# A change to a kernel

A Trainium2 kernel in Tile. Each change is traced through the code before it is run; then its result is given, and at the end why.

## The inputs

From the reference program:

~~~python
D_MODEL = 1024
BATCH = 1
SEQ = 256
DEPTH = 1
D_MIX = D_MODEL
D_POOL = D_MIX // 2
D_ATTN = D_MIX - D_POOL
POOL_WINDOWS = (2, 4, 8, 16)
N_POOL_GROUPS = len(POOL_WINDOWS)
POOL_GROUP_DIM = D_POOL // N_POOL_GROUPS
HEAD_DIM = 64
N_HEADS = D_ATTN // HEAD_DIM
DILATION_PAIRS = ((128, 1), (512, 4), (2048, 16))
Q_BLOCK = 128
D_PROJ_IN = D_POOL + 3 * D_ATTN
D_FF = 2816
N_MOD = 9
EPS = 1e-6
kernel_name = "hybrid_pool_dilated_attn_macaron_block"
_drawn_inputs = setup_inputs
def setup_inputs(seed: int = 0) -> dict:
    key = jax.random.key(seed)
    ks = jax.random.split(key, 20)
    f32 = jnp.float32
    L, D = DEPTH, D_MODEL
    def nrm(k, shape, fan_in, mult=1.0):
        return jax.random.normal(k, shape, f32) * (mult * fan_in ** -0.5)
    def gain(k, shape):
        return 1.0 + 0.05 * jax.random.normal(k, shape, f32)
    return {
        "x": jax.random.normal(ks[0], (BATCH, SEQ, D), f32),
        "c": jax.random.normal(ks[1], (BATCH, D), f32),
        "w_ada": nrm(ks[2], (L, D, N_MOD * D), D, 0.5),
        "b_ada": 0.02 * jax.random.normal(ks[3], (L, N_MOD * D), f32),
        "g_ffn1": gain(ks[4], (L, D)),
        "w1_gate": nrm(ks[5], (L, D, D_FF), D),
        "w1_up": nrm(ks[6], (L, D, D_FF), D),
        "w1_down": nrm(ks[7], (L, D_FF, D), D_FF),
        "g_mix": gain(ks[8], (L, D)),
        "w_in": nrm(ks[9], (L, D, D_PROJ_IN), D),
        "w_pool": nrm(ks[10], (L, N_POOL_GROUPS, POOL_GROUP_DIM, POOL_GROUP_DIM), POOL_GROUP_DIM),
        "pool_scale": gain(ks[11], (L, D_POOL)),
        "w_out": nrm(ks[12], (L, D_MIX, D), D_MIX),
        "g_ffn2": gain(ks[13], (L, D)),
        "w2_gate": nrm(ks[14], (L, D, D_FF), D),
        "w2_up": nrm(ks[15], (L, D, D_FF), D),
        "w2_down": nrm(ks[16], (L, D_FF, D), D_FF),
        "g_final": gain(ks[17], (D,)),
    }
def setup_inputs(seed=0):
    import zlib
    import numpy as np
    out = dict(_drawn_inputs(seed))
    spreads = {}
    factors = {'b_ada': 2.884, 'g_ffn1': 7.643, 'g_mix': 5.079, 'pool_scale': 5.448, 'g_ffn2': 7.552}
    for name, (base, spread) in spreads.items():
        noise = np.random.default_rng([zlib.crc32(name.encode()), seed]).standard_normal(out[name].shape)
        drawn = base * np.exp(spread * noise) if base else spread * noise
        out[name] = jnp.asarray(drawn.astype(out[name].dtype))
    for name, factor in factors.items():
        out[name] = (out[name] * factor).astype(out[name].dtype)
    return out
~~~

## The kernel

This version passes the check below.

~~~python
from contextlib import ExitStack, contextmanager
import numpy as np
import concourse.bass as bass
import concourse.tile as tile
from concourse import mybir
from concourse.bass import ts
from concourse.masks import make_identity
from concourse._compat import with_exitstack
F32 = mybir.dt.float32
F32R = mybir.dt.float32r
AF = mybir.ActivationFunctionType
ALU = mybir.AluOpType
P = 128
S = 256
NT = S // P
D = 1024
KD = D // P
DFF = 2816
NCH = DFF // 256
NMOD = 9
HEADS = 8
DH = 64
WINDOWS = (2, 4, 8, 16)
EPS = 1e-6
SH1, SC1, GT1, SH2, SC2, GT2, SH3, SC3, GT3 = range(NMOD)
LEAD = 4
HOLD = 4
AHEAD = 5
URGENT = 400
TURN = 3
TURN1 = 3
TURN2 = 3
AFTER1 = 3
T2 = 3
WOUT = (2, 0, 1, 3)
ADA = -60
EARLY = 0
FIRST = (0, 1, 4, 5, 2, 3)
WF1 = (1, 22)
WMIX = (0, 8)
WLEAD = (0, 4)
RAW = 4
SPIN = (4, 8, 8, 5)
PARTS = 11
PAD = 336
def lead_set(f, j):
    return (0, 1, 2, 3) if f == 1 or j < KD // 2 else (0, 1, 4, 5)
def plan():
    def pairs(m):
        return [("ada", (m * KD + 2 * i, m * KD + 2 * i + 1)) for i in range(KD // 2)]
    def both(sc, sh):
        return [("ada", (sc * KD + j, sh * KD + j)) for j in range(KD)]
    def ffn(f, first):
        units = []
        for ci in range(first, NCH):
            units += [("gu", (f, ci, 0)), ("gu", (f, ci, 1))]
            if 0 < ci < NCH - HOLD + 1:
                units.append(("down", (f, ci - 1)))
        return units + [("down", (f, ci)) for ci in range(NCH - HOLD, NCH)]
    def weave(main, extra, start, stop):
        out, done = [], 0
        for i, u in enumerate(main):
            out.append(u)
            upto = min(max(i + 1 - start, 0), stop - start) * len(extra) // (stop - start)
            out += extra[done:upto]
            done = max(done, upto)
        return out
    order = []
    first, third = both(SC1, SH1), both(SC3, SH3)
    for j in range(KD):
        if j == KD // 2:
            order += [("gu", (0, ci, 0)) for ci in (4, 5)]
        order += [first[j], ("lead", (0, j))]
    f1 = [("gu", (0, ci, 1)) for ci in (2, 3)] + [("down", (0, ci)) for ci in FIRST[:-1]]
    f1 += [u if u != ("down", (0, 5)) else ("down", (0, FIRST[-1])) for u in ffn(0, 6)]
    order += weave(f1, pairs(GT1) + both(SC2, SH2) + pairs(GT2)[:EARLY], *WF1)
    mix = [("win", (ci, h)) for ci in (1, 2, 3, 0) for h in range(2)] + [("wout", i) for i in WOUT]
    order += weave(mix, pairs(GT2)[EARLY:] + third[:KD // 2], *WMIX)
    order += weave([("lead", (1, j)) for j in range(KD)], third[KD // 2:], *WLEAD)
    f2 = ffn(1, LEAD)
    f2 = f2[:2] + [("down", (1, ci)) for ci in range(LEAD - 1)] + f2[2:]
    order += weave(f2, pairs(GT3), 8, len(f2) - 8)
    return order
def pack(inp):
    def f(name):
        return np.asarray(inp[name])
    adaT = f("w_ada")[0].T.reshape(NMOD * KD, P, D)
    gu, down = [], []
    for i in (1, 2):
        g = f(f"w{i}_gate")[0].reshape(KD, P, NCH, 256)
        u = f(f"w{i}_up")[0].reshape(KD, P, NCH, 256)
        gu.append(np.stack([g, u], axis=3))
        down.append(f(f"w{i}_down")[0].reshape(NCH, 2, P, D))
    win = f("w_in")[0].reshape(2, 4, P, 4, 512)
    wout = f("w_out")[0].reshape(4, 2, P, D)
    order = plan()
    w = np.empty((len(order), P, 2048), np.float32)
    for i, (kind, a) in enumerate(order):
        if kind == "ada":
            w[i].reshape(P, 2, D)[:] = adaT[list(a)].transpose(1, 0, 2)
        elif kind == "lead":
            w[i].reshape(P, LEAD, 2, 256)[:] = gu[a[0]][a[1], :, list(lead_set(*a))].transpose(1, 0, 2, 3)
        elif kind == "gu":
            w[i].reshape(P, 4, 2, 256)[:] = gu[a[0]][4 * a[2]:4 * a[2] + 4, :, a[1]].transpose(1, 0, 2, 3)
        elif kind == "down":
            w[i].reshape(P, 2, D)[:] = down[a[0]][a[1]].transpose(1, 0, 2)
        elif kind == "win":
            w[i].reshape(P, 4, 512)[:] = win[a[1], :, :, a[0]].transpose(1, 0, 2)
        else:
            w[i].reshape(P, 2, D)[:] = wout[a].transpose(1, 0, 2)
    vec = np.concatenate([
        f("b_ada")[0].reshape(NMOD * KD, P).T,
        f("g_ffn1")[0].reshape(KD, P).T,
        f("g_mix")[0].reshape(KD, P).T,
        f("g_ffn2")[0].reshape(KD, P).T,
        f("pool_scale")[0].reshape(4, P).T,
    ], axis=1)
    x = f("x")[0].reshape(NT, P, D).transpose(1, 0, 2).reshape(P, NT * D)
    wpool = f("w_pool")[0].transpose(1, 0, 2).reshape(P, 4 * P)
    return {
        "w": w, "vec": np.ascontiguousarray(vec), "x": np.ascontiguousarray(x),
        "c": np.ascontiguousarray(f("c")), "gf": np.ascontiguousarray(f("g_final")).reshape(1, D),
        "wpool": np.ascontiguousarray(wpool), "band": band(), "bias": bias_table(),
    }
def band():
    t = np.arange(S)
    out = np.zeros((P, 4, 2 * P + 16), np.float32)
    for g, win in enumerate(WINDOWS):
        cnt = np.minimum(t + 1, win).astype(np.float64)
        d = t[None, :] - t[:, None]
        b = np.where((d >= 0) & (d < win), 1.0 / cnt[None, :], 0.0) - (d == 0)
        out[:, g, :P + 16] = b[:P, :P + 16]
        out[:, g, P + 16:] = b[P:, P:]
    return out
def bias_table():
    d = P + np.arange(P)[:, None] - np.arange(S)[None, :]
    cnt = (d <= 128).astype(int) + (d % 4 == 0) + (d % 16 == 0)
    ok = (d >= 0) & (cnt > 0)
    out = np.empty((P, HEADS, S), np.float32)
    for h in range(HEADS):
        slope = 2.0 ** -(8.0 * (h + 1) / HEADS)
        out[:, h] = np.where(ok, slope * d - np.log(np.maximum(cnt, 1)), 1e30)
    return out.reshape(P, HEADS * S)
@with_exitstack
def block_kernel(ctx, tc, w, vec, x, c, gf, wpool, bandd, biasd, out):
    nc = tc.nc
    order = plan()
    const = ctx.enter_context(tc.tile_pool(name="const", bufs=1))
    tiny = ctx.enter_context(tc.tile_pool(name="tiny", bufs=2))
    lay = ctx.enter_context(tc.tile_pool(name="lay", bufs=1))
    rawp = ctx.enter_context(tc.tile_pool(name="rawp", bufs=RAW))
    hip = ctx.enter_context(tc.tile_pool(name="hip", bufs=PARTS))
    lop = ctx.enter_context(tc.tile_pool(name="lop", bufs=PARTS))
    npool = ctx.enter_context(tc.tile_pool(name="npool", bufs=3))
    work = ctx.enter_context(tc.tile_pool(name="work", bufs=2))
    dram = ctx.enter_context(tc.tile_pool(name="dram", bufs=1, space=bass.MemoryType.DRAM))
    accp = ctx.enter_context(tc.tile_pool(name="accp", bufs=4, space=bass.MemoryType.PSUM))
    psp = ctx.enter_context(tc.tile_pool(name="psp", bufs=4, space=bass.MemoryType.PSUM))
    mm = nc.tensor.matmul
    urgent = lambda: tc.high_priority(offset=URGENT)
    ffn1_pool = tc.tile_pool(name="ffn1", bufs=1, reuse_waits="tile")
    fp = [ffn1_pool.__enter__()]
    h = const.tile([P, NT * D], F32, name="h")
    cb = const.tile([P, D], F32, name="cb")
    ident = const.tile([P, P], F32, name="ident")
    lay.tile([P, PAD // 4], F32, name="lay")
    crow = work.tile([P, D], F32, name="crow", tag="gt", bufs=1)[0:1, :]
    vecs = const.tile([P, vec.shape[1]], F32, name="vecs")
    nc.sync.dma_start(h[:, 0:D], x[:, 0:D])
    nc.scalar.dma_start(crow, c)
    nc.sync.dma_start(h[:, D:2 * D], x[:, D:2 * D])
    nc.scalar.dma_start(vecs, vec)
    G1, PS = NMOD * KD, NMOD * KD + 3 * KD
    mod = const.tile([P, NMOD * KD], F32, name="mod")
    acol = const.tile([P, 3 * KD], F32, name="acol")
    make_identity(nc, ident)
    gains = const.tile([P, 3 * KD], F32, name="gains")
    mhalf = const.tile([P, 1], F32, name="mhalf")
    nc.gpsimd.memset(mhalf, -0.5)
    deps = const.tile([P, 1], F32, name="deps")
    nc.gpsimd.memset(deps, D * EPS)
    ones = work.tile([KD, P], F32, name="ones", tag="gs", bufs=1)[0:1, :]
    nc.vector.memset(ones, 1.0)
    pos = [0]
    ready = {}
    bulk = []
    queues = {}
    done_mod = set()
    place = {u: i for i, u in enumerate(order)}
    def order_dep(late, early, reason):
        tc.add_manual_dep(late, early.name, mybir.DependencyInfo(
            mybir.DependencyClass.NoSync, mybir.DependencyReason.DATA), reason=reason)
    @contextmanager
    def in_order():
        traced = nc.cur_bb.bb.instructions
        done, last = len(traced), {}
        yield last
        for i in traced[done:]:
            if i.engine in last:
                order_dep(i, last[i.engine], "in order")
            last[i.engine] = i
    def behind(cast, unit, kind):
        units, first = queues.get(cast.ins.engine, ((1e9, 1e9), None))
        if unit >= units[kind]:
            order_dep(cast.ins, first, "casts later")
    def casts_after(firsts, units):
        for f in firsts:
            queues[f.engine] = (units, f)
        for cast in bulk:
            if any(cast[0].ins.engine == f.engine for f in firsts):
                behind(*cast)
    def note(cast, unit, kind):
        bulk.append((cast, unit, kind))
        behind(cast, unit, kind)
    def fetch():
        i = pos[0]
        pos[0] += 1
        kind, a = order[i]
        raw = rawp.tile([P, 2048], F32, name=f"raw{i}", tag="raw")
        nc.sync.dma_start(raw, w[i])
        if kind == "ada":
            with tc.high_priority(offset=ADA if i >= 2 * KD else 0):
                for s, m in enumerate(a):
                    r = raw[:, ts(s, D)]
                    note(nc.vector.tensor_tensor_reduce(
                        r, r, cb, 1.0, vecs[:, m:m + 1], ALU.mult, ALU.add, mod[:, m:m + 1]), i, 1)
                    done_mod.add(m)
            return
        his, los = [], []
        for s in range(2):
            hi = hip.tile([P, 1024], F32R, name=f"hi{i}_{s}", tag="hi")
            lo = lop.tile([P, 1024], F32R, name=f"lo{i}_{s}", tag="lo")
            n = 1024 // (2 if i in (1, 2 * KD - 1) else 1)
            for o in range(0, 1024, n):
                src = raw[:, s * 1024 + o:s * 1024 + o + n]
                note(nc.scalar.copy(hi[:, o:o + n], src), i + s / 2, 0)
                note(nc.vector.tensor_tensor(lo[:, o:o + n], src, hi[:, o:o + n].bitcast(F32), ALU.subtract), i + s / 2, 0)
            his.append(hi)
            los.append(lo)
        ready[(kind, a)] = (his, los)
    def cols(halves, i):
        return halves[i // 2][:, ts(i % 2, 512)]
    def want(kind, a):
        i = place[(kind, a)]
        n = sum(1 for k, _ in order[i + 1:pos[0]] if k != "ada") if pos[0] > i else -1
        while pos[0] < len(order) and n < AHEAD:
            n += order[pos[0]][0] != "ada"
            fetch()
        return ready[(kind, a)]
    def split(hi_ap, lo_ap, src):
        nc.scalar.copy(hi_ap, src)
        nc.vector.tensor_tensor(lo_ap, src, hi_ap.bitcast(F32), ALU.subtract)
    def turn(src, name):
        pt = psp.tile([P, 4, P], F32, name=name, tag="ps")
        for i in range(4):
            nc.tensor.transpose(pt[:, i, :], src[:, ts(i, P)], ident)
        return pt
    def new_n(tag):
        return (npool.tile([P, KD, P], F32R, name=f"nh{tag}", tag="nh"),
                npool.tile([P, KD, P], F32R, name=f"nl{tag}", tag="nl"))
    def norm_rows(t, tag, accs, g, units):
        ss = None
        for b in range(2):
            tmp = work.tile([P, 512], F32, name=f"res{tag}{b}", tag="t2", bufs=T2)
            nc.vector.tensor_tensor(tmp, accs[b], g[:, ts(b, 512)], ALU.mult)
            hs = h[:, t * D + b * 512:t * D + b * 512 + 512]
            nc.vector.tensor_tensor(hs, hs, tmp, ALU.add)
            v = tiny.tile([P, 1], F32, name=f"v{tag}{b}", tag="v")
            nc.vector.tensor_tensor_reduce(tmp, hs, hs, 1.0, D * EPS if ss is None else ss, ALU.mult, ALU.add, v)
            ss = v
        r = tiny.tile([P, 1], F32, name=f"r{tag}", tag="r")
        nc.gpsimd.tensor_tensor(r, ss, mhalf, ALU.pow)
        xs = [work.tile([P, 512], F32, name=f"xs{tag}{b}", tag="t2", bufs=T2) for b in range(2)]
        rows = [nc.scalar.activation(xs[0], h[:, t * D:t * D + 512], AF.Copy, scale=r),
                nc.vector.tensor_scalar(xs[1], h[:, t * D + 512:t * D + D], r, None, ALU.mult)]
        casts_after([i.ins for i in rows], units)
        return xs
    def norm_mod(xs, which, shm, tag, t=None, xT=None):
        nh, nl = new_n(tag)
        with urgent(), in_order():
            for b in range(2):
                pt = turn(xs[b], f"xt{tag}{b}")
                if xT is not None and b == 1:
                    nc.scalar.copy(xT[:, :, ts(t, P)], pt)
                    continue
                n32 = work.tile([P, 4, P], F32, name=f"n32{tag}{b}", tag="t2", bufs=T2)
                for i in range(4):
                    j = 4 * b + i
                    a, s = acol[:, which * KD + j:which * KD + j + 1], mod[:, shm * KD + j:shm * KD + j + 1]
                    nc.scalar.activation(nh[:, j, :], pt[:, i, :], AF.Identity, bias=s, scale=a)
                    nc.scalar.activation(n32[:, i, :], pt[:, i, :], AF.Identity, bias=s, scale=a)
                    if i % 2:
                        nc.vector.tensor_tensor(nl[:, j - 1:j + 1, :], n32[:, i - 1:i + 1, :],
                                                nh[:, j - 1:j + 1, :].bitcast(F32), ALU.subtract)
        return nh, nl
    def scale_cols(which, scm, lo=0, hi=KD):
        assert all(m * KD + j in done_mod for j in range(lo, hi) for m in (scm, scm - 1))
        nc.vector.scalar_tensor_tensor(
            acol[:, which * KD + lo:which * KD + hi], mod[:, scm * KD + lo:scm * KD + hi], 1.0,
            gains[:, which * KD + lo:which * KD + hi], ALU.add, ALU.mult)
    def gate_rows(gtm, factor):
        assert all(gtm * KD + j in done_mod for j in range(KD))
        pt = psp.tile([KD, P], F32, name=f"gp{gtm}", tag="ps")
        nc.tensor.transpose(pt, mod[:, ts(gtm, KD)], ident)
        sb = work.tile([KD, P], F32, name=f"gs{gtm}", tag="gs", bufs=1)
        nc.scalar.activation(sb, pt, AF.Copy, scale=factor)
        d = dram.tile([KD, P], F32, name=f"gd{gtm}", tag=f"gd{gtm}")
        nc.scalar.dma_start(d, sb)
        g = work.tile([P, D], F32, name=f"gt{gtm}", tag="gt", bufs=1)
        nc.scalar.dma_start(g, d.rearrange("(o a) b -> o (a b)", o=1).to_broadcast([P, D]))
        return g
    def gemm(ps, nh, nl, k, whi, wlo, first, last):
        mm(ps, nh[:, k, :], whi, start=first, stop=False)
        mm(ps, nl[:, k, :], whi, start=False, stop=False)
        mm(ps, nh[:, k, :], wlo, start=False, stop=last)
    def ffn_chunk(f, ci, n, t, between={}):
        ps = psp.tile([P, 512], F32, name=f"gu{f}_{ci}_{t}", tag="ps")
        for hf in range(2):
            hi, lo = want("gu", (f, ci, hf))
            for k in range(4):
                if 4 * hf + k in between:
                    between[4 * hf + k]()
                gemm(ps, n[t][0], n[t][1], 4 * hf + k, cols(hi, k), cols(lo, k),
                     hf == 0 and k == 0, hf == 1 and k == 3)
        return ps
    def swiglu(f, ci, t, ps, pr=None):
        with urgent():
            sg = fp[0].tile([P, 256], F32, name=f"sg{f}_{ci}_{t}", tag="sg", bufs=2)
            nc.scalar.activation(sg, ps[:, 0:256], AF.Silu)
            if pr is None:
                pr = fp[0].tile([P, 256], F32, name=f"pr{f}_{ci}_{t}", tag="pr", bufs=4)
            nc.vector.tensor_tensor(pr, sg, ps[:, 256:512], ALU.mult)
        return pr
    def hidden_t(f, ci, t, pr):
        pt = psp.tile([P, 2, P], F32, name=f"ht{f}_{ci}_{t}", tag="ps")
        for i in range(2):
            nc.tensor.transpose(pt[:, i, :], pr[:, ts(i, P)], ident)
        hh = fp[0].tile([P, 2, P], F32R, name=f"hh{f}_{ci}_{t}", tag="hh", bufs=8)
        hl = fp[0].tile([P, 2, P], F32R, name=f"hl{f}_{ci}_{t}", tag="hl", bufs=8)
        with urgent():
            split(hh, hl, pt)
        return hh, hl
    def down(f, ci, t, hid, accs, banks=(0, 1)):
        hi, lo = want("down", (f, ci))
        hh, hl = hid
        for k in range(2):
            first, last = ci == 0 and k == 0, ci == NCH - 1 and k == 1
            for (a, ww, st, sp) in ((hh, hi, first, False), (hl, hi, False, False), (hh, lo, False, last)):
                for b in banks:
                    mm(accs[b], a[:, k, :], cols(ww, 2 * k + b), start=st, stop=sp)
    def new_acc(tag):
        return [[accp.tile([P, 512], F32, name=f"acc{tag}{t}{b}", tag="acc") for b in range(2)] for t in range(NT)]
    def lead_mod(which, scm, j, src, n):
        want("lead", (which // 2, j))
        with urgent():
            scale_cols(which, scm, j, j + 1)
            a, sh = acol[:, which * KD + j:which * KD + j + 1], mod[:, (scm - 1) * KD + j:(scm - 1) * KD + j + 1]
            n32 = work.tile([P, S], F32, name=f"n32l{which}{j}", tag="t2", bufs=T2)
            for t in range(NT):
                nc.scalar.activation(n[t][0][:, j, :], src[:, ts(t, P)], AF.Identity, bias=sh, scale=a)
            ends = [nc.scalar.activation(n32, src, AF.Identity, bias=sh, scale=a)]
            for t in range(NT):
                ends.append(nc.vector.tensor_tensor(n[t][1][:, j, :], n32[:, ts(t, P)], n[t][0][:, j, :].bitcast(F32),
                                                    ALU.subtract))
            if which == 0:
                u = place["lead", (0, j)]
                casts_after([i.ins for i in ends], (u + 0.5, u + 1))
    def lead_step(f, j, n, items, banks, tt=range(NT)):
        hi, lo = want("lead", (f, j))
        passes = ((0, hi), (1, hi), (0, lo))
        end = KD - 1 if f == 1 else KD // 2 - 1
        if j % (end + 1) < end:
            steps = [(p, ci, t) for p in range(3) for ci in items for t in tt]
        else:
            steps = [(p, ci, t) for ci in items for t in tt for p in range(3)]
        for p, ci, t in steps:
            a, ww = passes[p]
            last = j == KD - 1 or (ci, j) in ((2, end), (3, end))
            mm(banks[ci][t], n[t][a][:, j, :], cols(ww, lead_set(f, j).index(ci)), start=j == 0 and p == 0,
               stop=last and p == 2)
    def lead_out(f, banks, chunks):
        prl = [fp[0].tile([P, 4, 256], F32, name=f"prl{f}{b}", tag="prl", bufs=2) for b in range(2)]
        return {ci: [swiglu(f, ci, t, banks[ci][t], prl[i // 2][:, 2 * (i % 2) + t, :]) for t in range(NT)]
                for i, ci in enumerate(chunks)}
    def ffn_rest(f, ci0, n, prev, pci, accs, finish, gate):
        hid = {}
        for ci in range(ci0, NCH):
            ps0 = ffn_chunk(f, ci, n, 0)
            pr0 = swiglu(f, ci, 0, ps0)
            hid[pci] = [hidden_t(f, pci, t, prev[t]) for t in range(NT)]
            ps1 = ffn_chunk(f, ci, n, 1)
            pr1 = swiglu(f, ci, 1, ps1)
            if pci < NCH - HOLD:
                for t in range(NT):
                    down(f, pci, t, hid[pci][t], accs[t])
            prev, pci = [pr0, pr1], ci
            if ci == NCH - 2:
                gate()
        last = range(NCH - HOLD, NCH)
        for ci in last[:-1]:
            down(f, ci, 0, hid[ci][0], accs[0])
        hid[NCH - 1] = [hidden_t(f, NCH - 1, t, prev[t]) for t in range(NT)]
        down(f, NCH - 1, 0, hid[NCH - 1][0], accs[0])
        after = finish(0)
        for banks in ((0, 1),) if f == 0 else ((0,), (1,)):
            for ci in last:
                if after and ci == last[TURN]:
                    after()
                down(f, ci, 1, hid[ci][1], accs[1], banks)
    spin_ps = accp.tile([P, 2 * P], F32, name="spin", tag="acc")
    spin_in = ident.bitcast(mybir.dt.bfloat16)
    def spin(n):
        for _ in range(n):
            mm(spin_ps, spin_in[:, 0:P], spin_in, start=True, stop=True)
    def x_rows(t, b):
        return nc.scalar.activation(xs[t][:, ts(b, 512)], h[:, t * D + b * 512:t * D + b * 512 + 512], AF.Copy, scale=rs[t])
    def x_keep(t, b, pt):
        nc.scalar.copy(xT[b][:, :, ts(t, P)], pt)
    raw = [rawp.tile([P, 2048], F32, name=f"raw{i}", tag="raw") for i in range(2)]
    for r, ww in zip(raw, (w[0], w[1])):
        for s in range(2):
            nc.sync.dma_start(r[:, ts(s, D)], ww[:, ts(s, D)])
    pos[0] = 2
    his = [hip.tile([P, 1024], F32R, name=f"hi1_{s}", tag="hi") for s in range(2)]
    los = [lop.tile([P, 1024], F32R, name=f"lo1_{s}", tag="lo") for s in range(2)]
    ready[order[1]] = (his, los)
    xT = [fp[0].tile([P, 4, S], F32, name=f"xT{b}", tag="prl", bufs=2) for b in range(2)]
    xs, rs, turned = [], [], []
    n1 = [new_n(f"a{t}") for t in range(NT)]
    with in_order() as last:
        spin(SPIN[0])
        for b in range(2):
            pc = psp.tile([P, 512], F32, name=f"pc{b}", tag="ps")
            mm(pc, ones, crow[:, ts(b, 512)], start=True, stop=True)
            nc.scalar.activation(cb[:, ts(b, 512)], pc, AF.Silu)
        for t in range(NT):
            spin(SPIN[1 + t])
            xs.append(hip.tile([P, D], F32, name=f"xs{t}", tag="hi"))
            v = tiny.tile([P, 1], F32, name=f"vx{t}", tag="v")
            ht = h[:, ts(t, D)]
            nc.vector.tensor_tensor_reduce(xs[t], ht, ht, 1.0, D * EPS, ALU.mult, ALU.add, v)
            rs.append(tiny.tile([P, 1], F32, name=f"rx{t}", tag="r"))
            nc.gpsimd.tensor_tensor(rs[t], v, mhalf, ALU.pow)
            x_rows(t, 0)
            turned.append(turn(xs[t][:, 0:512], f"xt{t}0"))
        spin(SPIN[3])
        nc.vector.tensor_scalar(gains, vecs[:, G1:PS], float(D) ** 0.5, None, ALU.mult)
        for s, m in enumerate(order[0][1]):
            r = raw[0][:, ts(s, D)]
            nc.vector.tensor_tensor_reduce(r, r, cb, 1.0, vecs[:, m:m + 1], ALU.mult, ALU.add, mod[:, m:m + 1])
            done_mod.add(m)
        scale_cols(0, SC1, 0, 1)
        a, sh = acol[:, 0:1], mod[:, SH1 * KD:SH1 * KD + 1]
        n32 = work.tile([P, S], F32, name="n32l00", tag="t2", bufs=T2)
        for q in range(4):
            src = raw[1][:, ts(q, 512)]
            hi, lo = his[q // 2][:, ts(q % 2, 512)], los[q // 2][:, ts(q % 2, 512)]
            if q == 0:
                nc.vector.tensor_copy(hi, src)
                for t in range(NT):
                    nc.scalar.activation(n1[t][0][:, 0, :], turned[t][:, 0, :], AF.Identity, bias=sh, scale=a)
                    nc.vector.tensor_scalar(n32[:, ts(t, P)], turned[t][:, 0, :], a, sh, ALU.mult, ALU.add)
                for t in range(NT):
                    nc.vector.tensor_tensor(n1[t][1][:, 0, :], n32[:, ts(t, P)], n1[t][0][:, 0, :].bitcast(F32),
                                            ALU.subtract)
            else:
                nc.scalar.copy(hi, src)
                if q < 3:
                    x_keep(q - 1, 0, turned[q - 1])
            nc.vector.tensor_tensor(lo, src, hi.bitcast(F32), ALU.subtract)
    casts_after([last[e] for e in last if e in (nc.scalar.engine, nc.vector.engine)], (2, 2))
    nm = {}
    lead = {ci: [(psp if ci > 1 else accp).tile([P, 512], F32, name=f"ld{t}{ci}", tag="ps" if ci > 1 else "acc")
                 for t in range(NT)] for ci in range(LEAD)}
    for j in range(KD // 2):
        if j:
            lead_mod(0, SC1, j, xT[0][:, j, :], n1)
        lead_step(0, j, n1, (2, 3, 0, 1) if j else range(LEAD), lead)
        if j == 1:
            for t in range(NT):
                note(x_rows(t, 1), 4, 0)
    part = {}
    for ci in (2, 3):
        for t in range(NT):
            part[ci, t] = fp[0].tile([P, 512], F32, name=f"part{ci}{t}", tag="part", bufs=4)
            with urgent():
                nc.scalar.copy(part[ci, t], lead[ci][t])
    for ci in (4, 5):
        x_keep(ci - 4, 1, turn(xs[ci - 4][:, 512:D], f"xt{ci - 4}1"))
        lead[ci] = [psp.tile([P, 512], F32, name=f"ld{t}{ci}", tag="ps") for t in range(NT)]
        hi, lo = want("gu", (0, ci, 0))
        for t in range(NT):
            for k in range(KD // 2):
                gemm(lead[ci][t], n1[t][0], n1[t][1], k, cols(hi, k), cols(lo, k), k == 0, False)
    for j in range(KD // 2, KD):
        lead_mod(0, SC1, j, xT[1][:, j - KD // 2, :], n1)
        lead_step(0, j, n1, (4, 5, 0, 1), lead)
    prs = lead_out(0, lead, (4, 5, 0, 1))
    def second_half(ci, t):
        ps = psp.tile([P, 512], F32, name=f"sh{t}{ci}", tag="ps")
        hi, lo = want("gu", (0, ci, 1))
        for k in range(KD // 2):
            gemm(ps, n1[t][0], n1[t][1], KD // 2 + k, cols(hi, k), cols(lo, k), k == 0, k == KD // 2 - 1)
        pt = part[ci, t]
        with urgent():
            nc.vector.tensor_tensor(pt, pt, ps, ALU.add)
        return swiglu(0, ci, t, pt, pt[:, 0:256])
    def hids(ci):
        return [hidden_t(0, ci, t, prs[ci][t]) for t in range(NT)]
    def both_down(ci, hid):
        for t in range(NT):
            down(0, ci, t, hid[t], nm["acc"][t])
    def finish1(t):
        with urgent():
            if t == 0:
                scale_cols(1, SC2)
            xs = norm_rows(t, f"b{t}", nm["acc"][t], nm["g"],
                           (place["win", (1, 1)] + 0.5 if t == 0 else place["win", (3, 0)], place["win", (1, 0)]))
        return lambda: nm.update({t: norm_mod(xs, 1, SH2, f"b{t}")})
    prs[2] = [second_half(2, t) for t in range(NT)]
    h0 = hids(0)
    prs[3] = [second_half(3, 0)]
    h1 = hids(1)
    prs[3].append(second_half(3, 1))
    nm["acc"] = new_acc("f0")
    both_down(0, h0)
    h4 = hids(4)
    both_down(1, h1)
    h5 = hids(5)
    both_down(4, h4)
    h2 = hids(2)
    both_down(5, h5)
    both_down(2, h2)
    ffn_rest(0, 6, n1, prs[3], 3, nm["acc"], finish1, lambda: nm.update(g=gate_rows(GT1, 0.5)))
    ffn1_pool.__exit__(None, None, None)
    mix_pool = tc.tile_pool(name="mix", bufs=1, reuse_waits="tile")
    xp = mix_pool.__enter__()
    def zchunk(ci, t, scale=1.0, between={}):
        ps = accp.tile([P, 512], F32, name=f"zp{ci}{t}", tag="acc")
        for hf in range(2):
            hi, lo = want("win", (ci, hf))
            for k in range(4):
                if 4 * hf + k in between:
                    between[4 * hf + k]()
                gemm(ps, nm[t][0], nm[t][1], 4 * hf + k, cols(hi, k), cols(lo, k),
                     hf == 0 and k == 0, hf == 1 and k == 3)
        z = xp.tile([P, 512], F32, name=f"z{ci}{t}", tag="z", bufs=4)
        with urgent():
            nc.scalar.activation(z, ps, AF.Copy, scale=scale)
        return z
    qT = xp.tile([P, 4, S], F32, name="qT")
    kT = xp.tile([P, 4, S], F32, name="kT")
    probs = {}
    def scores(hd):
        hp, o = hd // 2, (hd % 2) * DH
        ps = psp.tile([P, 384], F32, name=f"sc{hd}", tag="ps")
        mm(ps[:, 0:P], qT[o:o + DH, hp, 0:P], kT[o:o + DH, hp, 0:P], start=True, stop=True)
        mm(ps[:, P:3 * P], qT[o:o + DH, hp, P:S], kT[o:o + DH, hp, :], start=True, stop=True)
        with urgent():
            if hd % 2 == 0:
                scores.bias = xp.tile([P, 2 * S], F32, name=f"bias{hd}", tag="bias", bufs=4)
                nc.scalar.dma_start(scores.bias, biasd[:, hd * S:hd * S + 2 * S])
            bias = scores.bias[:, ts(hd % 2, S)]
            p = xp.tile([P, 384], F32, name=f"p{hd}", tag="p", bufs=3)
            mx = tiny.tile([P, 2], F32, name=f"mx{hd}", tag="mx", bufs=4)
            den = tiny.tile([P, 2], F32, name=f"den{hd}", tag="den", bufs=4)
            rec = tiny.tile([P, 2], F32, name=f"rec{hd}", tag="rec", bufs=4)
            for t, sl in ((0, slice(0, P)), (1, slice(P, 3 * P))):
                nc.vector.tensor_tensor_reduce(p[:, sl], ps[:, sl], bias[:, P:S] if t == 0 else bias, 1.0, 3e38,
                                               ALU.add, ALU.min, mx[:, t:t + 1])
                nc.scalar.activation(p[:, sl], p[:, sl], AF.Exp, bias=mx[:, t:t + 1], scale=-1.0,
                                     accum_out=den[:, t:t + 1])
            nc.vector.reciprocal(rec, den)
            for t, sl in ((0, slice(0, P)), (1, slice(P, 3 * P))):
                nc.vector.tensor_scalar(p[:, sl], p[:, sl], rec[:, t:t + 1], None, ALU.mult)
        probs[hd] = p
    def heads_out(hp, v, y):
        pts = []
        for hd in (2 * hp, 2 * hp + 1):
            pt = psp.tile([P, 3, P], F32, name=f"pt{hd}", tag="ps")
            for i in range(3):
                nc.tensor.transpose(pt[:, i, :], probs[hd][:, ts(i, P)], ident)
            sb = xp.tile([P, 384], F32, name=f"pts{hd}", tag="pts", bufs=2)
            with urgent():
                nc.scalar.copy(sb, pt.rearrange("p a b -> p (a b)"))
            pts.append(sb)
        ps = psp.tile([P, S], F32, name=f"yt{hp}", tag="ps")
        for e in range(2):
            hd = 2 * hp + e
            o = slice(e * DH, e * DH + DH)
            mm(ps[o, :], v[0][:, ts(hd, DH)], pts[e][:, 0:S], start=True, stop=False)
            mm(ps[o, P:S], v[1][:, ts(hd, DH)], pts[e][:, S:384], start=False, stop=True)
        with urgent():
            for t in range(NT):
                split(y[t][0][:, 4 + hp, :], y[t][1][:, 4 + hp, :], ps[:, ts(t, P)])
    def pool_group(g, u, y):
        bands = xp.tile([P, 2 * P + 16], F32, name=f"bands{g}", tag="bands", bufs=4)
        nc.scalar.dma_start(bands, bandd[:, g])
        wp = xp.tile([P, P], F32, name=f"wp{g}", tag="wp", bufs=4)
        nc.scalar.dma_start(wp, wpool[:, ts(g, P)])
        ps = psp.tile([P, S], F32, name=f"po{g}", tag="ps")
        mm(ps[:, 0:P], u[0][:, ts(g, P)], bands[:, 0:P], start=True, stop=True)
        mm(ps[:, P:S], u[1][:, ts(g, P)], bands[:, P + 16:], start=True, stop=False)
        mm(ps[:, P:P + 16], u[0][:, ts(g, P)], bands[:, P:P + 16], start=False, stop=True)
        pl = xp.tile([P, S], F32, name=f"pl{g}", tag="pl", bufs=1)
        with urgent():
            nc.scalar.copy(pl, ps)
        p2 = psp.tile([P, S], F32, name=f"pw{g}", tag="ps")
        mm(p2, wp, pl, start=True, stop=True)
        with urgent():
            sc = vecs[:, PS + g:PS + g + 1]
            for t in range(NT):
                yh, yl = y[t]
                nc.scalar.activation(yh[:, g, :], p2[:, ts(t, P)], AF.Copy, scale=sc)
                nc.vector.scalar_tensor_tensor(yl[:, g, :], p2[:, ts(t, P)], sc, yh[:, g, :].bitcast(F32),
                                               ALU.mult, ALU.subtract)
    after = finish1(1)
    QS = -DH ** -0.5
    y = [new_n(f"y{t}") for t in range(NT)]
    z = {}
    def turn_heads(name, dst, t):
        def go():
            pt = turn(z[name], f"t{name}")
            with urgent():
                nc.scalar.copy(dst[:, :, ts(t, P)], pt)
        return go
    z["q0"] = zchunk(1, 0, QS)
    z["k0"] = zchunk(2, 0, 1.0, {AFTER1: after, 5: turn_heads("q0", qT, 0)})
    z["q1"] = zchunk(1, 1, QS, {3: turn_heads("k0", kT, 0)})
    z["k1"] = zchunk(2, 1, 1.0, {3: turn_heads("q1", qT, 1)})
    sc = [lambda hd=hd: scores(hd) for hd in range(HEADS)]
    ho = [lambda hp=hp: heads_out(hp, (z["v0"], z["v1"]), y) for hp in range(HEADS // 2)]
    z["v0"] = zchunk(3, 0, 1.0, {3: turn_heads("k1", kT, 1), 6: sc[0], 7: sc[1]})
    z["v1"] = zchunk(3, 1, 1.0, {1: sc[2]})
    z["u0"] = zchunk(0, 0, 1.0, {1: ho[0], 3: sc[3], 4: sc[4], 7: ho[1]})
    sc[5]()
    z["u1"] = zchunk(0, 1, 1.0, {1: sc[6], 3: ho[2], 4: sc[7], 6: lambda: nm.update(g2=gate_rows(GT2, 1.0))})
    for g in range(4):
        pool_group(g, (z["u0"], z["u1"]), y)
    ho[3]()
    mix_pool.__exit__(None, None, None)
    ffn2_pool = tc.tile_pool(name="ffn2", bufs=1, reuse_waits="tile")
    fp[0] = ffn2_pool.__enter__()
    acc2 = new_acc("m")
    xT3 = fp[0].tile([P, 4, S], F32, name="xT3", tag="prl", bufs=2)
    def wout(t, banks, after=None):
        for n, i in enumerate(WOUT):
            if after and n == TURN1:
                after()
            hi, lo = want("wout", i)
            yh, yl = y[t]
            for kk in range(2):
                k = 2 * i + kk
                for (a, ww, st, sp) in ((yh, hi, n + kk == 0, False), (yl, hi, False, False),
                                        (yh, lo, False, n == 3 and kk == 1)):
                    for b in banks:
                        mm(acc2[t][b], a[:, k, :], cols(ww, 2 * kk + b), start=st, stop=sp)
    n3 = {}
    def finish2(t):
        with urgent():
            if t == 0:
                scale_cols(2, SC3, 0, KD // 2)
            xs = norm_rows(t, f"c{t}", acc2[t], nm["g2"],
                           (place["lead", (1, 1)] + 0.5, place["lead", (1, 2)]) if t == 0 else
                           (place["lead", (1, 3)], place["lead", (1, 2)]))
        return lambda: n3.update({t: norm_mod(xs, 2, SH3, f"c{t}", t, xT3)})
    wout(0, (0, 1))
    after = finish2(0)
    wout(1, (0, 1), after)
    after = finish2(1)
    lead = [[None] * NT for ci in range(LEAD)]
    for t in range(NT):
        for ci in range(LEAD):
            lead[ci][t] = (psp if ci > 1 else accp).tile([P, 512], F32, name=f"le{t}{ci}", tag="ps" if ci > 1 else "acc")
        for j in range(KD // 2):
            if t == 0 and j == TURN2:
                after()
            lead_step(1, j, n3, range(LEAD), lead, (t,))
    for j in range(KD // 2, KD):
        lead_mod(2, SC3, j, xT3[:, j - KD // 2, :], n3)
        lead_step(1, j, n3, (2, 3, 0, 1), lead)
    gfb = fp[0].tile([P, D], F32, name="gfb")
    nc.scalar.dma_start(gfb, gf.to_broadcast([P, D]))
    nc.scalar.mul(gfb, gfb, float(D) ** 0.5)
    def finish3(t):
        with urgent():
            o = fp[0].tile([P, D], F32, name=f"o{t}", tag="prl", bufs=2)
            ss = tiny.tile([P, 4], F32, name=f"sso{t}", tag="sso", bufs=1)
            ht, g = h[:, ts(t, D)], nm["g3"]
            for part in (((0, 512),), ((512, 768), (768, D))):
                acc_b = nm["acc"][t][part[0][0] // 512]
                for a, b in part:
                    nc.vector.tensor_tensor(o[:, a:b], acc_b[:, a % 512:(b - 1) % 512 + 1], g[:, a:b], ALU.mult)
                for a, b in part:
                    nc.vector.tensor_tensor(ht[:, a:b], ht[:, a:b], o[:, a:b], ALU.add)
                for a, b in part:
                    sq = work.tile([P, 512], F32, name=f"sqo{t}{a}", tag="t2", bufs=T2)
                    n = (0, 512, 768).index(a)
                    nc.scalar.activation(sq[:, 0:b - a], ht[:, a:b], AF.Square, accum_out=ss[:, n:n + 1])
                    if n == 0:
                        nc.gpsimd.tensor_tensor(ss[:, 0:1], ss[:, 0:1], deps, ALU.add)
                for a, b in part:
                    nc.vector.tensor_tensor(o[:, a:b], ht[:, a:b], gfb[:, a:b], ALU.mult)
            v = tiny.tile([P, 1], F32, name=f"vo{t}", tag="v")
            nc.vector.tensor_scalar(v, ss[:, 1:2], ss[:, 2:3], ss[:, 0:1], ALU.add, ALU.add)
            r = tiny.tile([P, 1], F32, name=f"ro{t}", tag="r")
            nc.gpsimd.tensor_tensor(r, v, mhalf, ALU.pow)
            for a, b in ((0, 320), (320, 640)):
                nc.vector.tensor_scalar(o[:, a:b], o[:, a:b], r, None, ALU.mult)
                nc.sync.dma_start(out[t * P:(t + 1) * P, a:b], o[:, a:b])
            nc.scalar.activation(o[:, 640:D], o[:, 640:D], AF.Copy, scale=r)
            nc.scalar.dma_start(out[t * P:(t + 1) * P, 640:D], o[:, 640:D])
    prs = lead_out(1, lead, (2, 3, 0, 1))
    ps0 = ffn_chunk(1, LEAD, n3, 0)
    pr0 = swiglu(1, LEAD, 0, ps0)
    hid = [[hidden_t(1, ci, t, prs[ci][t]) for t in range(NT)] for ci in range(2)]
    ps1 = ffn_chunk(1, LEAD, n3, 1)
    pr1 = swiglu(1, LEAD, 1, ps1)
    nm["acc"] = new_acc("f1")
    for ci in range(LEAD):
        if ci > 1:
            hid.append([hidden_t(1, ci, t, prs[ci][t]) for t in range(NT)])
        for t in range(NT):
            down(1, ci, t, hid[ci][t], nm["acc"][t])
    ffn_rest(1, LEAD + 1, n3, [pr0, pr1], LEAD, nm["acc"], finish3, lambda: nm.update(g3=gate_rows(GT3, 0.5)))
    finish3(1)
    ffn2_pool.__exit__(None, None, None)
_INS = ["w", "vec", "x", "c", "gf", "wpool", "band", "bias"]
_OUTS = [((S, D), "float32")]
def kernel(**inputs):
    import concourse.bacc as _bacc
    from concourse.bass_utils import run_bass_kernel_spmd as _run
    packed = pack(inputs)
    nc = _bacc.Bacc("TRN2", target_bir_lowering=False, num_devices=1)
    arrays, args = {}, []
    for name in _INS:
        a = np.ascontiguousarray(packed[name])
        arrays[f"in_{name}_dram"] = a
        args.append(nc.dram_tensor(f"in_{name}_dram", a.shape, mybir.dt.from_np(a.dtype), kind="ExternalInput").ap())
    for i, (shape, dtype) in enumerate(_OUTS):
        dt = mybir.dt.from_np(np.dtype(dtype))
        args.append(nc.dram_tensor(f"out_{i}_dram", shape, dt, kind="ExternalOutput").ap())
    with tile.TileContext(nc) as tc:
        block_kernel(tc, *args)
    r = _run(nc, [arrays], core_ids=[0])
    return np.asarray(r.results[0]["out_0_dram"]).reshape(1, S, D)
~~~

## The check

Each version is built for the chip and then run in the instruction-level simulator with its race detector on. The run must end, and the outputs must be finite and agree with the reference within bounds. A version can fail by a data race, a semaphore race, a deadlock, NaN or inf, wrong values, a read of memory that it has not written, or a refusal by the build. The simulator fills memory that was never written with NaN and refuses most reads of bytes that still belong to an earlier tile. Tile gives a tile its slot at its first write; tiles of one tag take their slots in the order in which the code first writes them, while other ready work may be reordered; a deadlock over slots is found when the kernel is built.

## Change 1, to the kernel above

~~~diff
--- before.py
+++ after.py
@@ -37,7 +37,7 @@
 EARLY = 0
 FIRST = (0, 1, 4, 5, 2, 3)
 WF1 = (1, 22)
-WMIX = (0, 8)
+WMIX = (4, 12)
 WLEAD = (0, 4)
 RAW = 4
 SPIN = (4, 8, 8, 5)
@@ -185,6 +185,7 @@
     ready = {}
     bulk = []
     queues = {}
+    casts = {}
     done_mod = set()
     place = {u: i for i, u in enumerate(order)}
     def order_dep(late, early, reason):
@@ -197,8 +198,13 @@
         yield last
         for i in traced[done:]:
             if i.engine in last:
-                order_dep(i, last[i.engine], "in order")
-            last[i.engine] = i
+                order_dep(i, last[i.engine][1], "in order")
+            last[i.engine] = (last.get(i.engine, (i,))[0], i)
+    def line_up(*groups):
+        for (_, early), (late, _) in zip(groups, groups[1:]):
+            order_dep(late, early, "line up")
+    def halves_of(units, e):
+        return [(casts[u, s][e],) * 2 for u in units for s in range(2)]
     def behind(cast, unit, kind):
         units, first = queues.get(cast.ins.engine, ((1e9, 1e9), None))
         if unit >= units[kind]:
@@ -235,6 +241,7 @@
                 src = raw[:, s * 1024 + o:s * 1024 + o + n]
                 note(nc.scalar.copy(hi[:, o:o + n], src), i + s / 2, 0)
                 note(nc.vector.tensor_tensor(lo[:, o:o + n], src, hi[:, o:o + n].bitcast(F32), ALU.subtract), i + s / 2, 0)
+                casts[order[i], s] = bulk[-2][0].ins, bulk[-1][0].ins
             his.append(hi)
             los.append(lo)
         ready[(kind, a)] = (his, los)
@@ -258,6 +265,7 @@
     def new_n(tag):
         return (npool.tile([P, KD, P], F32R, name=f"nh{tag}", tag="nh"),
                 npool.tile([P, KD, P], F32R, name=f"nl{tag}", tag="nl"))
+    chain = {}
     def norm_rows(t, tag, accs, g, units):
         ss = None
         for b in range(2):
@@ -274,10 +282,11 @@
         rows = [nc.scalar.activation(xs[0], h[:, t * D:t * D + 512], AF.Copy, scale=r),
                 nc.vector.tensor_scalar(xs[1], h[:, t * D + 512:t * D + D], r, None, ALU.mult)]
         casts_after([i.ins for i in rows], units)
+        chain[tag, "rows"] = [(i.ins, i.ins) for i in rows]
         return xs
     def norm_mod(xs, which, shm, tag, t=None, xT=None):
         nh, nl = new_n(tag)
-        with urgent(), in_order():
+        with urgent(), in_order() as last:
             for b in range(2):
                 pt = turn(xs[b], f"xt{tag}{b}")
                 if xT is not None and b == 1:
@@ -292,6 +301,7 @@
                     if i % 2:
                         nc.vector.tensor_tensor(nl[:, j - 1:j + 1, :], n32[:, i - 1:i + 1, :],
                                                 nh[:, j - 1:j + 1, :].bitcast(F32), ALU.subtract)
+        chain[tag, "mod"] = [last[nc.scalar.engine], last[nc.vector.engine]]
         return nh, nl
     def scale_cols(which, scm, lo=0, hi=KD):
         assert all(m * KD + j in done_mod for j in range(lo, hi) for m in (scm, scm - 1))
@@ -468,7 +478,7 @@
                 if q < 3:
                     x_keep(q - 1, 0, turned[q - 1])
             nc.vector.tensor_tensor(lo, src, hi.bitcast(F32), ALU.subtract)
-    casts_after([last[e] for e in last if e in (nc.scalar.engine, nc.vector.engine)], (2, 2))
+    casts_after([last[e][1] for e in last if e in (nc.scalar.engine, nc.vector.engine)], (2, 2))
     nm = {}
     lead = {ci: [(psp if ci > 1 else accp).tile([P, 512], F32, name=f"ld{t}{ci}", tag="ps" if ci > 1 else "acc")
                  for t in range(NT)] for ci in range(LEAD)}
@@ -515,8 +525,17 @@
             if t == 0:
                 scale_cols(1, SC2)
             xs = norm_rows(t, f"b{t}", nm["acc"][t], nm["g"],
-                           (place["win", (1, 1)] + 0.5 if t == 0 else place["win", (3, 0)], place["win", (1, 0)]))
-        return lambda: nm.update({t: norm_mod(xs, 1, SH2, f"b{t}")})
+                           (place["win", (1, 1)] + 0.5 if t == 0 else place["win", (3, 0)], place["win", (1, 0)] + 1))
+        def after():
+            nm[t] = norm_mod(xs, 1, SH2, f"b{t}")
+            if t == 1:
+                r0, m0, r1, m1 = [chain[f"b{u}", kind] for u in range(NT) for kind in ("rows", "mod")]
+                soon = [halves_of([("win", (1, 1)), ("win", (2, 0))], e)[1:] for e in range(2)]
+                late = [halves_of([("win", (2, 1))], e) for e in range(2)]
+                line_up(r0[0], *soon[0], m0[0], *late[0], r1[0], m1[0])
+                line_up(r0[1], *soon[1], m0[1])
+                line_up(r1[1], *late[1], m1[1])
+        return after
     prs[2] = [second_half(2, t) for t in range(NT)]
     h0 = hids(0)
     prs[3] = [second_half(3, 0)]
@@ -662,8 +681,17 @@
                 scale_cols(2, SC3, 0, KD // 2)
             xs = norm_rows(t, f"c{t}", acc2[t], nm["g2"],
                            (place["lead", (1, 1)] + 0.5, place["lead", (1, 2)]) if t == 0 else
-                           (place["lead", (1, 3)], place["lead", (1, 2)]))
-        return lambda: n3.update({t: norm_mod(xs, 2, SH3, f"c{t}", t, xT3)})
+                           (place["lead", (1, 4)], place["lead", (1, 2)]))
+        def after():
+            n3[t] = norm_mod(xs, 2, SH3, f"c{t}", t, xT3)
+            if t == 1:
+                r0, m0, r1, m1 = [chain[f"c{u}", kind] for u in range(NT) for kind in ("rows", "mod")]
+                soon = [halves_of([("lead", (1, 1)), ("lead", (1, 2))], e)[1:] for e in range(2)]
+                late = [halves_of([("lead", (1, 3))], e) for e in range(2)]
+                line_up(r0[0], *soon[0], m0[0], *late[0], r1[0], m1[0])
+                line_up(r0[1], *soon[1], m0[1])
+                line_up(r1[1], *late[1], m1[1])
+        return after
     wout(0, (0, 1))
     after = finish2(0)
     wout(1, (0, 1), after)
~~~

### Trace

1. The hunks, in order.
- `WMIX = (4, 12)`: where the eight `ada` units fall among the twelve `win`/`wout` units. This changes `plan()`, and so `raw` slot order and `mod` timing.
- `casts`, the pair form of `last` in `in_order`, `line_up`, `halves_of`: Python bookkeeping plus NoSync edges.
- `fetch`: records the scalar and vector cast of each half.
- `chain`, filled in `norm_rows` and `norm_mod`.
- `casts_after([last[e][1] ...])`: follows the pair form.
- `finish1`: the second limit is now `place["win", (1, 0)] + 1`, and `after` adds edges when `t == 1`.
- `finish2`: the first limit for t=1 is now `("lead", (1, 4))`, with the same kind of edges.
- No tile, shape, PSUM bank or hand-written semaphore changes.

2. The weave. `mix` is win (1,0), (1,1), (2,0), (2,1), (3,0), (3,1), (0,0), (0,1), then wout 2, 0, 1, 3. The extras are 4 GT2 pairs and `third[:4]`, 8 in all. `upto = min(max(i+1-4,0),8)*8//8` gives 0 for i=0..3, 1 at i=4, 4 at i=7 and 8 at i=11. So GT2 follows (3,0), (3,1), (0,0), (0,1), and `third[0..3]` follows the four wouts. Nothing is dropped. `pack` calls the same `plan()`, so `w` rows and fetches agree.

3. Is `mod` complete at the asserts? `gate_rows(GT2, 1.0)` is called in chunk u1 at key 6, after `want("win", (0, 1))`. That call fetches until five non-ada units lie ahead: wout 2, 0, 1, 3 and lead (1,0). Every GT2 pair and `third[0..3]` lies before lead (1,0), so `done_mod` holds them and the reads are traced after the writes. `scale_cols(2, SC3, 0, KD // 2)` comes later still. `third[4..7]` follows leads 0..3, and `lead_mod` at j=4 calls `want` first. Both asserts hold.

4. Names and pair shapes. `last[i.engine] = (last.get(i.engine, (i,))[0], i)` keeps (first, last). The three readers are the edge in `in_order` with `[1]`, `casts_after` with `[1]`, and `chain[tag, "mod"]`, which wants the pair and runs after the `with` has filled it. `rows` gives `(i.ins, i.ins)`, and `halves_of` gives `(x,) * 2`. `line_up` unpacks `(_, early), (late, _)`, so the late group's first instruction follows the early group's last. All shapes match.

5. Do the `casts` keys exist? The key is `(order[i], s)` with `order[i] = ("win", (1, 1))`, the form asked for. For b, `after` at t=1 runs in `zchunk(2, 0, ...)` at k=3, once win (2,0) is wanted and five units past it are fetched. For c it runs at `j == TURN2` = 2, when `want` for lead (1,1) has already fetched to lead (1,6). `bulk[-2]` and `bulk[-1]` are the scalar and vector casts just noted. The split cast (`n = 512`) occurs only at units 1 and 15, not used here. No missing key.

6. Do the new edges close a cycle for b? Scalar: row b0, casts (1,1)s1, (2,0)s0, (2,0)s1, norm_mod b0, casts (2,1)s0 and s1, row b1, norm_mod b1. Vector: row b0, the same three casts, mod b0; and separately row b1, casts (2,1), mod b1. `casts_after` for b0 already puts units from (1,1)+0.5 after row b0, and for b1 units from (3,0) after row b1; both agree with the chain. A (2,1) `lo` cast needs its `hi`, which scalar makes before row b1. The vector cast waits for vector row b1, while scalar row b1 waits only for the scalar cast. No cycle among the edges alone.

7. Slots of `hi` and `lo` for b, 11 each. Number tiles from down 7: down 7 = 0,1; 8 = 2,3; 9 = 4,5; 10 = 6,7; win (1,0) = 8,9; (1,1) = 10,11; (2,0) = 12,13; (2,1) = 14,15. Could mod b0 wait on a tile held by a matmul that waits on mod b0? Tile 13 needs tile 2, down 8, released. Its last reader is the t=1 down of ci 8, traced before `after()` at `last[TURN]` = ci 10, and it needs only `hid`. Tile 15 needs tile 4, down 9, likewise before the turn. Row b1 needs all t=1 downs, and none of them reads mod b0. Win (3,0) at 16,17 needs tile 6, read by down 10, before row b1. This closes.

8. `raw` slots for b, 4. Row b0 lies behind nothing from the win units. Raws for (1,0) to (2,1) are four, and (1,0) and (1,1)s0 are not held behind mod b0. (2,1) holds its raw until the vector cast after row b1, while row b1 needs only the scalar copy from it. The GT2 adas now sit behind vector row b1, and their raws come after (3,0); nothing up to mod b1 reads them. The `place + 1` limit equals the place of (1,1), and no ada lies between (1,0) and (1,1). Closed.

9. `t2` slots, 3. Code order is res b0 ×2, xs b0 ×2, n32 b0 ×2, then res b1 ×2, xs b1 ×2. Res b1 0 is first written after n32 b0 1, so mod b0's scalar instructions up to that first write already preceded row b1; the new scalar order mod b0 → row b1 points the same way. The slots come free through the transposes and vector subtractions, which need no b1 instruction.

10. The same for c. Tiles: wout 2 = 24,25; wout 0 = 26,27; wout 1 = 28,29; wout 3 = 30,31; lead 0 = 32,33; 1 = 34,35; 2 = 36,37; 3 = 38,39; 4 = 40,41. Lead 2 s1 (37) needs tile 26, wout 0, read at t=1 as n=1. `after()` comes at n = `TURN1` = 3, so that reader is earlier. Lead 3 s1 (39) needs 28, wout 1, n=2, also earlier. Lead 4 is now behind row c1 and needs tile 30, wout 3; row c1 itself follows that t=1 wout. Had lead 3 stayed behind row c1 there would be a cycle with `late`; the limit moved to `(1, 4)` avoids it.

11. `raw` slots for c. Order: lead 0, third4, lead 1, third5, lead 2, third6, lead 3, third7, lead 4. Third6 has unit ≥ place of lead (1,2), so it is held until vector row c1. Row c1 on scalar needs lead 3's copy, hence lead 3's raw. Among the four slots third6 may be stuck, but lead 1 and third5 come free, third5 lying below that limit, and lead 2 comes free before vector mod c0. Lead 3 gets its slot. Third7 and lead 4 wait for row c1, which needs neither.

12. PSUM for c and the late adas. `le02` and `le03` hold two of the four `ps` slots, and xtc1's two turns fit the other two before `le12`. Lead steps j=0,1 read leads 0 and 1, cast before mod c0. For GT2, tile `gp` precedes the `po` tiles in `ps`; the last GT2 ada follows win (0,1), whose `hi` tile 23 needs tile 12, win (2,0), released by chunks k0 and k1 before u1. Once wout 0 is cast, `third3` can get a raw at the latest: tile 27 needs 16, win (3,0), released by v1. No cycle.

13. Data ordering. The added edges are NoSync between instructions of one engine: scalar with scalar, vector with vector. They only restrict order, and Tile's own tracking still covers every tile access, so races and stale reads gain no new path. Arithmetic is unchanged.

14. Weighing. The riskiest new constraint is scalar lead 3 before row c1 with third6 held in `raw`; it closes because four slots leave room for lead 3 and because the limit `place["lead", (1, 4)]` no longer puts lead 3 behind row c1. No fault was found, so the forecast is that the change builds and passes. The remaining risk is a slot deadlock at build.

Verdict before the run: it passes the check (chance of passing: 87 in 100).

### Result

The version passed the check. It also gave the right result on a Trainium2 chip.

## Why change 1 passed

A near version deadlocked:

~~~text
DeadlockException: Deadlock detected!
Tile raw82_2752 (needed by I-2753, InstDMACopy from kernel.py::226) is waiting for a slot of tag 'raw' of pool 'rawp' (bufs=4); all of that tag's slots are held by raw78_2591, raw79_2595, raw80_2617, raw81_2621.
If the tiles on a line above must be live at the same time, raise bufs= for their tag or give some of them another tag.
  line 771, in kernel: with tile.TileContext(nc) as tc:
~~~

From that version to this one:

~~~diff
--- before.py
+++ after.py
@@ -682,5 +682,5 @@
             xs = norm_rows(t, f"c{t}", acc2[t], nm["g2"],
                            (place["lead", (1, 1)] + 0.5, place["lead", (1, 2)]) if t == 0 else
-                           (place["lead", (1, 3)], place["lead", (1, 2)]))
+                           (place["lead", (1, 4)], place["lead", (1, 2)]))
         def after():
             n3[t] = norm_mod(xs, 2, SH3, f"c{t}", t, xT3)
~~~

The easiest break is scalar lead 3 for the c rows. `late` holds the casts of `("lead", (1, 3))`, and `line_up(r0[0], *soon[0], m0[0], *late[0], r1[0], m1[0])` puts its scalar casts before row c1. `casts_after`, through `behind`, puts every cast with `unit >= units[kind]` after that row. The new limit `place["lead", (1, 4)]` starts at lead 4, so the two sets do not meet.

In the near version the limit was `(1, 3)`: each scalar lead 3 cast had to follow row c1 and also precede it. Counted from `plan()`, raw78 is third6, raw79 lead 3, raw80 third7, raw81 lead 4, and raw82 lead 5. That is exactly the message: lead 3 is in the cycle, lead 4 follows row c1, both adas follow the vector row, and lead 5 finds no slot. The message names only the slots; the cast cycle behind them comes from the code.

With the limit at lead 4, lead 3's scalar casts run, row c1 follows, and then the held adas and lead 4 free their slots. Vector agrees: `line_up(r1[1], *late[1], m1[1])` wants those casts after the vector row, and the scalar row does not wait for them.

The trace in hindsight. Step 10 decided it: "Had lead 3 stayed behind row c1 there would be a cycle with `late`", which is the near version's fault. Step 11 counted the `raw` slots, and its held units, third6, third7 and lead 4, are three of the four in the message. The fourth is lead 3.

Step 5 misreads a constant: the code has `TURN2 = 3`, not 2, so for c `after` runs before lead step j=3, when `want` for lead (1,2) has already fetched to lead (1,7). The keys it asks for, leads 1 to 3, exist either way. Step 12's count of lead steps carries the same slip: j=2 also comes before that turn, and lead 2's casts stand in `soon` ahead of mod c0, so nothing there changes.

The pass settles the open slot-deadlock risk of step 14 for this build. The message confirms which tag fills up; the scalar cycle itself is read from the code.

To carry over. When a change adds explicit same-engine edges beside a threshold rule that already orders casts after a row, check each unit at the threshold: a cast placed before the row by one and after it by the other is a cycle, and it may be reported as a full tile tag.
